# A change to a kernel

A Trainium2 kernel in raw Bass. Each change is traced through the code before it is run; then its result is given, and at the end why.

## The inputs

From the reference program:

~~~python
D_MODEL = 1024
BATCH = 1
SEQ = 1024
DEPTH = 1
MIX_WIDTH = 2 * D_MODEL
HEAD_DIM = 128
GDN_HEADS = 6
MLSTM_HEADS = 6
MEM_HEADS = 4
GDN_W = GDN_HEADS * HEAD_DIM
MLSTM_W = MLSTM_HEADS * HEAD_DIM
MEM_W = MEM_HEADS * HEAD_DIM
N_MEM = 256
CONV_WIDTH = 4
CHUNK = 64
EPS = 1e-6
SPLITS = [GDN_W, GDN_W, GDN_W, GDN_HEADS, GDN_HEADS, GDN_W,
          MLSTM_W, MLSTM_W, MLSTM_W, MLSTM_HEADS, MLSTM_HEADS, MLSTM_W, MLSTM_W,
          MEM_W, MEM_W]
IN_COLS = 4 * GDN_W + 2 * GDN_HEADS + 5 * MLSTM_W + 2 * MLSTM_HEADS + 2 * MEM_W
kernel_name = 'hybrid_gdn_mlstm_memxattn_block'
_drawn_inputs = setup_inputs
def setup_inputs(seed: int = 0) -> dict:
    key = jax.random.key(seed)
    ks = jax.random.split(key, 16)
    f32 = jnp.float32
    nrm = jax.random.normal
    x = nrm(ks[0], (BATCH, SEQ, D_MODEL), f32)
    mem = nrm(ks[1], (BATCH, N_MEM, D_MODEL), f32)
    norm_g = 1.0 + 0.02 * nrm(ks[2], (DEPTH, D_MODEL), f32)
    w_in = nrm(ks[3], (DEPTH, D_MODEL, IN_COLS), f32) * D_MODEL ** -0.5
    conv_w = nrm(ks[4], (DEPTH, CONV_WIDTH, 3 * GDN_W), f32) * CONV_WIDTH ** -0.5
    gdn_a_log = jnp.log(jax.random.uniform(ks[5], (DEPTH, GDN_HEADS), f32, minval=1.0, maxval=16.0))
    dt = jnp.exp(jax.random.uniform(ks[6], (DEPTH, GDN_HEADS), f32,
                                    minval=math_log(1e-3), maxval=math_log(1e-1)))
    gdn_dt_bias = dt + jnp.log(-jnp.expm1(-dt))
    gdn_norm_g = 1.0 + 0.02 * nrm(ks[7], (DEPTH, HEAD_DIM), f32)
    mlstm_i_bias = 0.1 * nrm(ks[8], (DEPTH, MLSTM_HEADS), f32)
    mlstm_f_bias = jax.random.uniform(ks[9], (DEPTH, MLSTM_HEADS), f32, minval=3.0, maxval=6.0)
    mlstm_norm_g = 1.0 + 0.02 * nrm(ks[10], (DEPTH, MLSTM_HEADS, HEAD_DIM), f32)
    mem_norm_g = 1.0 + 0.02 * nrm(ks[11], (DEPTH, D_MODEL), f32)
    w_mem_kv = nrm(ks[12], (DEPTH, D_MODEL, 2 * MEM_W), f32) * D_MODEL ** -0.5
    w_out = nrm(ks[13], (DEPTH, MIX_WIDTH, D_MODEL), f32) * MIX_WIDTH ** -0.5
    final_norm_g = 1.0 + 0.02 * nrm(ks[14], (D_MODEL,), f32)
    return {'x': x, 'mem': mem, 'norm_g': norm_g, 'w_in': w_in, 'conv_w': conv_w,
            'gdn_a_log': gdn_a_log, 'gdn_dt_bias': gdn_dt_bias, 'gdn_norm_g': gdn_norm_g,
            'mlstm_i_bias': mlstm_i_bias, 'mlstm_f_bias': mlstm_f_bias, 'mlstm_norm_g': mlstm_norm_g,
            'mem_norm_g': mem_norm_g, 'w_mem_kv': w_mem_kv, 'w_out': w_out,
            'final_norm_g': final_norm_g}
def setup_inputs(seed=0):
    import zlib
    import numpy as np
    out = dict(_drawn_inputs(seed))
    spreads = {}
    factors = {'norm_g': 2.989,
     'gdn_a_log': 3.04,
     'gdn_norm_g': 136.571,
     'mlstm_i_bias': 64.0,
     'mlstm_norm_g': 149.86,
     'mem_norm_g': 36.602,
     'final_norm_g': 23.864}
    for name, (base, spread) in spreads.items():
        noise = np.random.default_rng([zlib.crc32(name.encode()), seed]).standard_normal(out[name].shape)
        drawn = base * np.exp(spread * noise) if base else spread * noise
        out[name] = __import__('jax').numpy.asarray(drawn.astype(out[name].dtype))
    for name, factor in factors.items():
        out[name] = (out[name] * factor).astype(out[name].dtype)
    return out
~~~

## The kernel

This version passes the check below. Parts that the changes do not touch are left out, as marked.

~~~python
from contextlib import ExitStack
import concourse.bass as bass
import numpy as np
from concourse import mybir
F32 = mybir.dt.float32
F32R = mybir.dt.float32r
ALU = mybir.AluOpType
ACT = mybir.ActivationFunctionType
AX = mybir.AxisListType
P = 128
D_MODEL = 1024
SEQ = 1024
N_MEM = 256
MIX = 2 * D_MODEL
KT = D_MODEL // P
NC = SEQ // P
HALF = 512
GH, MH, XH = 6, 6, 4
HEADS = GH + MH + XH
GW, MW, XW = GH * P, MH * P, XH * P
EPS = 1e-6
# ... lines 22 to 25 left out
GDN, MLSTM, MEM = range(3)
BLOCKS = {GDN: [G_Q, G_K, G_V, G_Z], MLSTM: [M_Q, M_K, M_V, M_O, M_Z], MEM: [X_Q, X_Z]}
SLOTS = {GDN: [0, 1, 0, 1], MLSTM: [0, 1, 2, 0, 1], MEM: [0, 1]}
TERMS = 3
UNIT = KT * TERMS
LEVELS = 7
R_GA, R_MF, R_GB, R_MI = 0, 32, 64, 96
T_G, T_E, T_F, T_L, T_X, T_NE, NTAB = 0, 1, 2, 3, 4, 5, 6
PAST = 3
def uses(slot, head, block):
    kind, h = head
    n = SLOTS[kind][:block + 1].count(slot)
    if slot == 2:
        return 1 + h + n
    return {GDN: 2 * h, MLSTM: 2 * GH + 2 * h, MEM: 2 * GH + 2 * MH + h}[kind] + n + KV_USES
KV_USES = 4
UNITS = {GDN: 8, MLSTM: 10, MEM: 4}
def units_before(head):
    kind, h = head
# ... lines 45 to 60 stand in the diff
            s += [f"r{c}", f"y{c}", f"s{c}"]
        return s + ["turn"]
# ... lines 63 to 65 left out
def plan(kind, nxt):
    total = UNITS[nxt] * UNIT if nxt is not None else 0
    fill, done, out = dict(FILL[kind]), 0, {}
    for s in order(kind):
        done = min(total, done + fill[s])
        out[s] = done
    out["end"] = total
    return out
class Steps:
    def __init__(self, eng, sem, base=0):
        self.eng, self.sem, self.base, self.n = eng, sem, base, 0
    def done(self, ins):
        self.n += 1
        ins.then_inc(self.sem, 1)
        self.eng.wait_ge(self.sem, self.base + self.n)
def build(nc, x, mem, norm_g, w_in, conv_w, a_log, dt_bias, gdn_g, i_bias, f_bias, mlstm_g,
          mem_g, w_kv, w_out, final_g, out, mixed):
    ctx = ExitStack()
    with ctx:
# ... lines 85 to 93 left out
        def flat(t):
            return t[:, :, :, :].rearrange("p a b c -> p (a b c)")
        def over(ap, n):
            return ap.unsqueeze(2).broadcast_to([P, ap.shape[1], n])
        def each(ap, n):
            return ap.unsqueeze(1).broadcast_to([P, n, ap.shape[1]])
        ident = sb("ident", [P, P])
        upper = sb("upper", [P, P])
# ... lines 102 to 105 left out
        minus_half = sb("minus_half", [P, 16])
# ... lines 107 to 111 left out
        ht = sb("ht", [P, NTAB, NC])
        hguard = sb("hguard", [P, NC])
# ... lines 114 to 117 left out
        sm = sb("sm", [P, 12, 16])
        state = sb("state", [P, P + 1])
# ... lines 120 to 129 left out
        w_raw = [sb(f"w_raw{s}", [P, KT, P]) for s in range(3)]
        w_hi = [sb(f"w_hi{s}", [P, KT, P], F32R) for s in range(3)]
        w_lo = [sb(f"w_lo{s}", [P, KT, P], F32R) for s in range(3)]
        raw = sb("raw", [P, 5, PAST + SEQ])
        work_at = place[0]
        qk = sb("qk", [P, NC, 2, P])
        vt = sb("vt", [P, SEQ])
        sz = sb("sz", [P, SEQ])
        gu = sb("gu", [P, NC, P])
        dd = sb("dd", [P, NC, 2, P])
        pair = sb("pair", [P, NC, 2, P])
# ... lines 141 to 144 left out
        xx = [sb(f"xx{i}", [P, NC, P]) for i in range(2)]
        fk = sb("fk", [P, NC, P])
        nv = sb("nv", [P, NC, P])
# ... lines 148 to 151 left out
        num_den = sb("num_den", [P, NC, P + 1], offset=xx_at)
# ... lines 153 to 192 left out
        S = {n: sem(n) for n in names}
        w_loaded = [sem(f"w_loaded{s}") for s in range(3)]
        w_hi_done = [sem(f"w_hi_done{s}") for s in range(3)]
# ... lines 196 to 198 left out
        TILES = [(mem, 0), (mem, 1)] + [(x, t) for t in range(NC)]
# ... lines 200 to 280 left out
        def _(pool):
            def split_hi(slot, n, loaded, free):
                pool.wait_ge(w_loaded[slot], loaded)
                if free is not None:
                    pool.wait_ge(S["unit_done"], free)
                plain()
                pool.tensor_copy(w_hi[slot][:, :, :], w_raw[slot][:, :, :]).then_inc(w_hi_done[slot], 1)
            def plain():
                pool.sem_inc(S["pool_turn"], 1)
# ... lines 290 to 316 left out
            pool.memset(raw[:, 0:3, 0:PAST], 0.0).then_inc(S["consts"], 1)
            for i in range(2 + NC):
# ... lines 319 to 323 left out
                if 1 <= i <= 2 * XH:
                    b = i - 1
                    split_hi(b % 2, b // 2 + 1, 16 * (b // 2 + 1), b - 1 if b >= 2 else None)
# ... lines 327 to 395 stand in the diff
                plain()
                pool.tensor_copy(qk[:, :, 1, :], raw[:, 0, PAST:].rearrange("p (c t) -> p c t", c=NC))\
# ... lines 398 to 400 left out
                pool.wait_ge(S["m_tab"], h + 1)
                pool.tensor_tensor(gu[:, :, :], each(upper[:, :], NC), over(ht[:, T_G, :], P), ALU.mult)\
# ... lines 403 to 423 stand in the diff
                pool.tensor_copy(hkv[:, 1, :], kv[:, bass.ds(h + XH, 1), :].rearrange("p a m -> p (a m)"))\
                    .then_inc(S["x_kv"], 1)
# ... lines 426 to 444 stand in the diff
                    pool.wait_ge(S[f"o_load{j}"], 16 * (i + 1))
                    pool.tensor_copy(wo_hi[j][:, i, :], wo_raw[j][:, :]).then_inc(S[f"o_hi{j}"], 1)
            for t in range(NC):
                pool.wait_ge(S["o_ms"], t + 1)
                pool.tensor_tensor(sm[:, 1, 0:1], sm[:, 0, 0:1], minus_half[:, 0:1], ALU.pow).then_inc(S["o_rs"], 1)
        @block.scalar
        def _(act):
            def unit_copy(head, u, free):
                act.wait_ge(S["unit_done"], units_before(head) + u + 1)
                b, half = u // 2, u % 2
                if half == 0:
# ... lines 456 to 465 stand in the diff
                    act.wait_ge(S[f"x_loaded{i % 2}"], 16 * (i // 2 + 1))
                    if i:
# ... lines 468 to 507 left out
                .then_inc(S["gate_exp"], 1)
            act.wait_ge(S["gate_sum"], 1)
# ... lines 510 to 534 stand in the diff
                    advance(nxt, st, cum[f"r{c}"], free)
                    if c:
                        act.wait_ge(S["g_qs"], 7 * h + c)
                        if c > 2:
# ... lines 539 to 544 stand in the diff
            def mlstm(h, nxt):
                cum, st = plan(MLSTM, nxt and nxt[0]), [0]
                def free(b):
# ... lines 548 to 553 left out
                act.wait_ge(S["head_done"], h + GH + 1)
                act.wait_ge(S["unit_out"], units_before((MLSTM, h)) + 10)
                act.activation(vt[:, :], raw[:, 3, PAST:], ACT.Sigmoid).then_inc(S["m_sig"], 1)
# ... lines 557 to 563 left out
                for half in range(2):
                    act.wait_ge(S["m_o"], 2 * h + half + 1)
                    act.activation(flat(pair)[:, SEQ + half * HALF:SEQ + (half + 1) * HALF], ps[:, 2 + half, :], ACT.Copy)\
                        .then_inc(S["m_sg"], 1)
                for c in range(NC):
                    advance(nxt, st, cum[f"c{c}"], free)
                    if c:
                        act.wait_ge(S["m_qc"], 7 * h + c)
                        if c > 2:
# ... lines 573 to 582 stand in the diff
                        act.wait_ge(S["x_q"], h + 1)
                act.wait_ge(S["head_done"], h + GH + MH + 1)
# ... lines 585 to 591 stand in the diff
                    act.activation(flat(dd)[:, c * N_MEM:(c + 1) * N_MEM], ps[:, 2 + c // 2, (c % 2) * N_MEM:(c % 2 + 1) * N_MEM],
# ... lines 593 to 605 stand in the diff
                gdn(h, (GDN, h + 1))
            gdn(GH - 1, (MLSTM, 0))
# ... lines 608 to 616 stand in the diff
                    act.wait_ge(S["o_mx"], 16 * (t + 1))
                    if t >= 2:
                        act.wait_ge(S["o_ps"], 2 * (t - 1))
                    act.activation(mx_hi[t % 2][:, :, :], mx_raw[:, :, :], ACT.Copy).then_inc(S["o_mhi"], 1)
                if t:
                    act.wait_ge(S["o_y"], 2 * t)
                    act.activation(y_sq[:, :], y[:, :], ACT.Square, accum_out=sm[:, 2, 0:1]).then_inc(S["o_sq"], 1)
        @block.vector
        def _(dve):
            def split_lo(slot, n):
                dve.wait_ge(w_hi_done[slot], n)
                dve.tensor_tensor(w_lo[slot][:, :, :], w_raw[slot][:, :, :], w_hi[slot][:, :, :].bitcast(F32),
                                  ALU.subtract).then_inc(w_split[slot], 1)
            def advance(nxt, st, upto, more=True):
                while (st[0] + 1) * UNIT <= upto:
                    u = st[0]
                    st[0] += 1
                    slot = SLOTS[nxt[0]][u // 2]
                    if u % 2 and slot < 2 and more:
                        split_lo(slot, uses(slot, nxt, u // 2) + 1)
# ... lines 637 to 701 left out
            dve.tensor_scalar(tab[:, :, T_NE, :], tab[:, :, T_E, :], -1.0, None, ALU.mult).then_inc(S["head_done"], 1)
            dve.wait_ge(S["head_done"], 1)
            def finish(H, ot, base, gain):
                dve.wait_ge(S["mix_stored"], 16 * (H + 1))
                for half in range(2):
                    cols = slice(half * HALF, (half + 1) * HALF)
                    dve.wait_ge(ot, base + half + 1)
                    if gain is None:
                        ins = dve.tensor_tensor(mix[:, cols], ps[:, 2 + half, :], sz[:, cols], ALU.mult)
                    else:
# ... lines 712 to 721 stand in the diff
                dve.tensor_copy(ht[:, :, :], tab[:, bass.ds(h, 1), :, :].rearrange("p a k c -> p (a k) c"))\
                    .then_inc(S["g_tab"], 1)
                step.done(dve.tensor_copy(hconv[:, :], params[:, 0:72].rearrange("p (g h) -> p g h", h=GH)[:, :, bass.ds(h, 1)]
                                          .rearrange("p g a -> p (g a)")))
                dve.wait_ge(S["g_tab"], h + 1)
                for b, dst in enumerate((flat(pair)[:, 0:SEQ], flat(pair)[:, SEQ:],
                                         nv[:, :, :].rearrange("p c t -> p (c t)"))):
                    dve.wait_ge(S["unit_out"], units_before((GDN, h)) + 2 * b + 2)
                    step.done(dve.tensor_scalar(dst, raw[:, b, 0:SEQ], hconv[:, b:b + 1], None, ALU.mult))
                    for tap in range(1, 4):
                        ins = dve.scalar_tensor_tensor(out=dst, in0=raw[:, b, tap:tap + SEQ],
                                                       scalar=hconv[:, 3 * tap + b:3 * tap + b + 1], in1=dst,
                                                       op0=ALU.mult, op1=ALU.add)
# ... lines 735 to 742 stand in the diff
                dve.tensor_tensor(sm[:, 4, 0:NC], sums[:, :, 0], root[:, :, 0], ALU.mult)
# ... lines 744 to 750 stand in the diff
                    dve.tensor_tensor(pair[:, 2 * i:2 * i + 2, :, :].rearrange("p c two t -> p (c two t)"), ps[:, 2 + i, :],
                                      dd[:, 2 * i:2 * i + 2, :, :].rearrange("p c two t -> p (c two t)"), ALU.mult)\
                        .then_inc(S["g_pair"], 1)
                for half in range(2):
                    c4 = slice(4 * half, 4 * half + 4)
                    dve.wait_ge(S["g_kt"], 2 * h + half + 1)
                    dve.tensor_tensor(fk[:, c4, :], ps[:, 6 + half, :].rearrange("p (c t) -> p c t", c=4),
                                      over(ht[:, T_F, c4], P), ALU.mult).then_inc(S["g_fk"], 1)
                for half in range(2):
                    c4 = slice(4 * half, 4 * half + 4)
                    dve.wait_ge(S["g_vt"], 2 * h + half + 1)
                    dve.tensor_tensor(nv[:, c4, :], ps[:, 2 + half, :].rearrange("p (c t) -> p c t", c=4),
# ... lines 763 to 769 stand in the diff
                    x_low = halves(xx[l % 2], l)[0]
# ... lines 771 to 774 left out
                    if l == 0:
                        dve.wait_ge(S["g_x"], 7 * h + 1)
                        dve.wait_ge(S["g_m0"], h + 1)
                        dve.tensor_tensor(m_low, x_low, m_low, ALU.add).then_inc(S["g_m"], 1)
                        continue
                    if l < LEVELS - 1:
                        dve.wait_ge(S["g_b"], 5 * h + l)
                        dve.tensor_tensor(m_low, packed(5, l), m_low, ALU.add).then_inc(S["g_m"], 1)
# ... lines 783 to 789 stand in the diff
                                                 in1=nv[:, c, :], op0=ALU.mult, op1=ALU.add).then_inc(S["g_r"], 1)
# ... lines 791 to 793 left out
                    if c < NC - 1:
# ... lines 795 to 797 left out
                        else:
                            ins = dve.scalar_tensor_tensor(out=state[:, 0:P], in0=state[:, 0:P], scalar=ht[:, T_L, c:c + 1],
# ... lines 800 to 802 left out
                    if c == 0:
                        ins = dve.tensor_copy(gu[:, 0, :], ps[:, 6, 0:P])
                    else:
# ... lines 806 to 826 stand in the diff
                dve.tensor_copy(hguard[:, :], guard[:, bass.ds(h, 1), :].rearrange("p a c -> p (a c)"))
                dve.tensor_copy(hnorm[:, :], params[:, bass.ds(h + 73, 1)])
                dve.tensor_copy(ht[:, :, :], tab[:, bass.ds(h + GH, 1), :, :].rearrange("p a k c -> p (a k) c"))\
                    .then_inc(S["m_tab"], 1)
                dve.wait_ge(S["m_tab"], h + 1)
                for half in range(2):
                    c4 = slice(4 * half, 4 * half + 4)
                    dve.wait_ge(S["m_v"], 2 * h + half + 1)
# ... lines 835 to 841 stand in the diff
                    dve.tensor_tensor(flat(pair)[:, half * HALF:(half + 1) * HALF], ps[:, 4 + half, :],
                                      flat(dd)[:, half * HALF:(half + 1) * HALF], ALU.mult).then_inc(S["m_pm"], 1)
                for half in range(2):
                    c4 = slice(4 * half, 4 * half + 4)
                    dve.wait_ge(S["m_k"], 2 * h + half + 1)
# ... lines 847 to 853 stand in the diff
                            ins = dve.tensor_copy(state[:, :], ps[:, 5, 0:P + 1])
                        else:
                            ins = dve.scalar_tensor_tensor(out=state[:, :], in0=state[:, :], scalar=ht[:, T_L, c:c + 1],
# ... lines 857 to 859 left out
                    if c == 0:
                        ins = dve.tensor_copy(num_den[:, 0, :], ps[:, 6, 0:P + 1])
                    else:
# ... lines 863 to 885 stand in the diff
            MEM_STEPS = 5
            def memory(h, nxt, more):
                cum, st = plan(MEM, nxt and nxt[0]), [0]
                step = Steps(dve, S["x_dve"], h * MEM_STEPS)
                dve.wait_ge(S["x_v"], h + 1)
                dve.tensor_copy(vm[:, :, :].rearrange("p a t -> p (a t)"), ps[:, 2, 0:2 * P]).then_inc(S["x_vm"], 1)
                for i in range(4):
                    dve.wait_ge(S["x_sc"], 4 * h + i + 1)
                    step.done(dve.tensor_reduce(sm[:, 0, 2 * i:2 * i + 2],
                                                ps[:, 2 + i, :].rearrange("p (c m) -> p c m", c=2), AX.X, ALU.max))
                    dve.tensor_scalar(sm[:, 1, 2 * i:2 * i + 2], sm[:, 0, 2 * i:2 * i + 2], -SCALE, None, ALU.mult)\
                        .then_inc(S["x_nb"], 1)
                if nxt is not None:
                    advance(nxt, st, cum["probs"], more)
                dve.wait_ge(S["x_p"], 8 * h + 8)
                step.done(dve.reciprocal(sm[:, 3, 0:NC], sm[:, 2, 0:NC]))
                probs = flat(dd).rearrange("p (c m) -> p c m", c=NC)
                dve.tensor_tensor(probs, probs, over(sm[:, 3, 0:NC], N_MEM), ALU.mult).then_inc(S["x_pn"], 1)
                assert step.n == MEM_STEPS, step.n
                finish(h + GH + MH, S["x_o"], 2 * h, None)
                if nxt is not None:
                    advance(nxt, st, cum["end"], more)
# ... lines 908 to 948 left out
        def _(pe):
# ... lines 950 to 953 left out
            def project(nxt, st, upto):
                kind = nxt[0]
                while st[0] < upto:
                    u, i = divmod(st[0], UNIT)
                    st[0] += 1
                    slot, half = SLOTS[kind][u // 2], u % 2
                    if i == 0:
                        if half == 0:
                            pe.wait_ge(w_split[slot], uses(slot, nxt, u // 2))
                        pe.wait_ge(S["unit_out"], units_before(nxt) + u - 1)
                    k, term = divmod(i, TERMS)
                    w, v = products(slot, xn_hi, xn_lo, slice(half * HALF, (half + 1) * HALF), k, term)
                    mm = pe.matmul(ps[:, half, :], w, v, start=(i == 0), stop=(i == UNIT - 1))
                    if i == UNIT - 1:
                        mm.then_inc(S["unit_done"], 1)
# ... lines 969 to 1014 left out
            def decay(gu_ready, out):
                pe.wait_ge(*gu_ready)
                for half in range(2):
# ... lines 1018 to 1041 stand in the diff
                    for c in (2 * i, 2 * i + 1):
                        mm = pe.matmul(ps[:, 2 + i, (c % 2) * 2 * P:(c % 2 + 1) * 2 * P], qk[:, c, 0, :],
# ... lines 1044 to 1046 left out
                for half in range(2):
                    pe.wait_ge(S["g_exp"], 2 * h + half + 1)
# ... lines 1049 to 1051 left out
                pe.wait_ge(S["g_silu"], 4 * h + 3)
# ... lines 1053 to 1087 left out
                for c in range(NC):
# ... lines 1089 to 1105 left out
                    if c < NC - 1:
                        pe.matmul(ps[:, 5, 0:P], fk[:, c, :], zed[:, c % 2, :], start=True, stop=True).then_inc(S["g_up"], 1)
                    if c >= 2:
                        pe.wait_ge(S["g_o"], 8 * h + c - 1)
# ... lines 1110 to 1116 stand in the diff
                project(nxt, st, cum["v"])
                pe.wait_ge(S["head_done"], h + GH + 1)
                pe.wait_ge(S["unit_out"], units_before((MLSTM, h)) + 6)
# ... lines 1120 to 1150 left out
                for c in range(NC):
# ... lines 1152 to 1161 left out
                    if c >= 2:
                        pe.wait_ge(S["m_nd"], 8 * h + c - 1)
# ... lines 1164 to 1170 stand in the diff
                if nxt is not None:
                    project(nxt, st, cum["v"])
# ... lines 1173 to 1250 left out
~~~

## The check

Each version is built for the chip and then run in the instruction-level simulator with its race detector on. The run must end, and the outputs must be finite and agree with the reference within bounds. A version can fail by a data race, a semaphore race, a deadlock, NaN or inf, wrong values, a read of memory that it has not written, or a refusal by the build. The simulator fills memory that was never written with NaN and refuses most reads of bytes that still belong to an earlier tile.

## Change 1, to the kernel above

~~~diff
--- before.py
+++ after.py
@@ -45,16 +45,16 @@
     return PRE_UNITS + {GDN: 8 * h, MLSTM: 8 * GH + 10 * h, MEM: 8 * GH + 10 * MH + 4 * h}[kind]
 PRE_UNITS = 2 * XH + 2
 FILL = {
-    GDN: [("sums", 56), ("decay", 8), ("pairs", 8)] + [(f"a{l}", 3) for l in range(LEVELS)]
+    GDN: [("decay", 32), ("sums", 48), ("pairs", 8)] + [(f"a{l}", 3) for l in range(LEVELS)]
          + [(f"b{l}", 3) for l in range(1, LEVELS)]
-         + [(s, 3) for c in range(NC) for s in (f"r{c}", f"y{c}", f"s{c}")] + [("turn", 8)],
+         + [(f"{s}{c}", n) for c in range(NC) for s, n in (("r", 3), ("y", 2), ("s", 2))] + [("turn", 9)],
     MLSTM: [("v", 16), ("decay", 16), ("pairs", 24), ("k", 16), ("o", 16)]
            + [(f"c{c}", 8) for c in range(NC)] + [("turn", 24)],
     MEM: [("v", 8), ("scores", 8), ("probs", 40), ("out", 24)],
 }
 def order(kind):
     if kind == GDN:
-        s = ["sums", "decay", "pairs", "a0"]
+        s = ["decay", "sums", "pairs", "a0"]
         for l in range(1, LEVELS):
             s += [f"a{l}", f"b{l}"]
         for c in range(NC):
@@ -327,69 +327,40 @@
             split_hi(2, 1, 64, None)
             for slot in range(2):
                 split_hi(slot, KV_USES + 1, 16 * (KV_USES + 1), 2 * XH - 1 + slot)
-            def advance_split(kind, h, nxt, more, state, upto):
-                while (state[0] + 1) * UNIT <= upto:
-                    u = state[0]
-                    state[0] += 1
-                    slot = SLOTS[nxt[0]][u // 2]
-                    if u % 2 and slot < 2 and more:
-                        n = uses(slot, nxt, u // 2) + 1
-                        split_hi(slot, n, n * 16, units_before(nxt) + u + 1)
             def start_split(nxt):
                 if nxt is not None and nxt[0] == MLSTM:
                     n = uses(2, nxt, 2)
                     split_hi(2, n, 48 + n * 16, units_before(nxt) - 4)
-            st = [0]
-            advance_split(None, None, (GDN, 0), True, st, UNITS[GDN] * UNIT)
             def gdn(h, nxt):
-                cum, st = plan(GDN, nxt and nxt[0]), [0]
-                T = T_G
-                pool.wait_ge(S["head_done"], h + 1)
+                pool.wait_ge(S["g_tab"], h + 1)
+                pool.tensor_tensor(gu[:, :, :], each(upper[:, :], NC), over(ht[:, T_G, :], P), ALU.mult)\
+                    .then_inc(S["g_gu"], 1)
                 start_split(nxt)
                 plain()
                 pool.memset(xx[0][:, :, :], 0.0).then_inc(S["g_xz"], 1)
                 pool.tensor_copy(minv[:, :, :], each(ident[:, :], NC)).then_inc(S["g_m0"], 1)
-                pool.wait_ge(S["g_tab"], h + 1)
-                pool.tensor_tensor(gu[:, :, :], each(upper[:, :], NC), over(ht[:, T_G, :], P), ALU.mult)\
-                    .then_inc(S["g_gu"], 1)
-                pool.wait_ge(S["g_silu"], 4 * h + 2)
-                pool.tensor_tensor(flat(dd), flat(qk), flat(qk), ALU.mult).then_inc(S["g_sq"], 1)
-                advance_split(GDN, h, nxt, True, st, cum["sums"])
                 pool.wait_ge(S["g_sse"], h + 1)
                 pool.tensor_tensor(sm[:, 1, :], sm[:, 0, :], minus_half[:, :], ALU.pow).then_inc(S["g_rk"], 1)
-                pool.wait_ge(S["g_exp"], 2 * h + 2)
-                pool.wait_ge(S["g_w"], h + 1)
-                pool.tensor_tensor(dd[:, :, 1, :], xx[1][:, :, :], each(upper[:, :], NC), ALU.mult)\
-                    .then_inc(S["pool_early"], 1)
-                pool.wait_ge(S["pool_early"], 2 * h + 1)
-                pool.tensor_tensor(dd[:, :, 0, :], dd[:, :, 1, :], over(sm[:, 2, 0:NC], P), ALU.mult)\
-                    .then_inc(S["g_dd"], 1)
+                pool.wait_ge(S["g_dd"], h + 1)
+                plain()
                 pool.memset(xx[1][:, :, :], 0.0).then_inc(S["g_xz"], 1)
-                advance_split(GDN, h, nxt, True, st, cum["pairs"])
                 pool.wait_ge(S["g_pair"], 4 * h + 4)
                 pool.tensor_tensor(minv_t[:, :, :], pair[:, :, 0, :], each(first_t[:, :], NC), ALU.mult)\
                     .then_inc(S["pool_early"], 1)
-                pool.wait_ge(S["pool_early"], 2 * h + 2)
+                pool.wait_ge(S["pool_early"], h + 1)
                 pool.tensor_tensor(minv_t[:, :, :], minv_t[:, :, :], each(ident[:, :], NC), ALU.add)\
                     .then_inc(S["g_mt0"], 1)
                 for l in range(2, LEVELS):
-                    advance_split(GDN, h, nxt, True, st, cum[f"b{l - 1}"])
                     pool.wait_ge(S["g_m"], 6 * h + l - 1)
                     if l > 2:
                         pool.wait_ge(S["g_mt"], 6 * h + l - 2)
                     plain()
                     pool.memset(xx[l % 2][:, :, :], 0.0).then_inc(S["g_xz"], 1)
-                for c in range(NC):
-                    advance_split(GDN, h, nxt, True, st, cum[f"s{c}"])
-                advance_split(GDN, h, nxt, True, st, cum["turn"])
-                pool.wait_ge(S["g_o"], 8 * h + 8)
-                pool.tensor_tensor(fk[:, :, :], gu[:, :, :], gu[:, :, :], ALU.mult).then_inc(S["g_osq"], 1)
-                pool.wait_ge(S["g_oms"], h + 1)
-                pool.tensor_tensor(sm[:, 6, 0:NC], sm[:, 5, 0:NC], minus_half[:, 0:NC], ALU.pow)\
-                    .then_inc(S["g_ors"], 1)
-                advance_split(GDN, h, nxt, True, st, cum["end"])
+                for half in range(2):
+                    c4 = slice(4 * half, 4 * half + 4)
+                    pool.wait_ge(S["g_oms"], 2 * h + half + 1)
+                    pool.tensor_tensor(sm[:, 6, c4], sm[:, 5, c4], minus_half[:, c4], ALU.pow).then_inc(S["g_ors"], 1)
             def mlstm(h, nxt):
-                cum, st = plan(MLSTM, nxt and nxt[0]), [0]
                 pool.wait_ge(S["head_done"], h + GH + 1)
                 start_split(nxt)
                 pool.wait_ge(S["unit_out"], units_before((MLSTM, h)) + 10)
@@ -403,21 +374,15 @@
                     .then_inc(S["m_gu"], 1)
                 pool.wait_ge(S["m_sig"], 2 * h + 2)
                 pool.tensor_tensor(sz[:, :], sz[:, :], raw[:, 4, PAST:], ALU.mult).then_inc(S["m_gate"], 1)
-                advance_split(MLSTM, h, nxt, True, st, cum["decay"])
                 pool.wait_ge(S["m_exp"], 2 * h + 2)
                 pool.tensor_tensor(dd[:, 0:4, :, :].rearrange("p a b t -> p (a b) t"),
                                    dd[:, 4:8, :, :].rearrange("p a b t -> p (a b) t"),
                                    each(upper[:, :], NC), ALU.mult).then_inc(S["m_dd"], 1)
-                for s in ["pairs", "k", "o"] + [f"c{c}" for c in range(NC)] + ["turn"]:
-                    advance_split(MLSTM, h, nxt, True, st, cum[s])
-                pool.wait_ge(S["m_h"], h + 1)
-                pool.tensor_tensor(fk[:, :, :], nv[:, :, :], nv[:, :, :], ALU.mult).then_inc(S["m_hsq"], 1)
-                pool.wait_ge(S["m_ms"], h + 1)
-                pool.tensor_tensor(sm[:, 6, 0:NC], sm[:, 5, 0:NC], minus_half[:, 0:NC], ALU.pow)\
-                    .then_inc(S["m_rs"], 1)
-                advance_split(MLSTM, h, nxt, True, st, cum["end"])
-            def memory(h, nxt, more):
-                cum, st = plan(MEM, nxt and nxt[0]), [0]
+                for half in range(2):
+                    c4 = slice(4 * half, 4 * half + 4)
+                    pool.wait_ge(S["m_ms"], 2 * h + half + 1)
+                    pool.tensor_tensor(sm[:, 6, c4], sm[:, 5, c4], minus_half[:, c4], ALU.pow).then_inc(S["m_rs"], 1)
+            def memory(h):
                 pool.wait_ge(S["head_done"], h + GH + MH + 1)
                 plain()
                 pool.tensor_copy(hkv[:, 0, :], kv[:, bass.ds(h, 1), :].rearrange("p a m -> p (a m)"))
@@ -426,19 +391,14 @@
                 pool.wait_ge(S["unit_out"], units_before((MEM, h)) + 2)
                 plain()
                 pool.tensor_copy(vt[:, :], raw[:, 0, PAST:]).then_inc(S["x_q"], 1)
-                if nxt is not None:
-                    advance_split(MEM, h, nxt, more, st, cum["out"])
-                    advance_split(MEM, h, nxt, more, st, cum["end"])
             with pool.Fori(0, GH - 1) as h:
                 gdn(h, (GDN, h + 1))
             gdn(GH - 1, (MLSTM, 0))
             with pool.Fori(0, MH - 1) as h:
                 mlstm(h, (MLSTM, h + 1))
             mlstm(MH - 1, (MEM, 0))
-            with pool.Fori(0, XH - 2) as h:
-                memory(h, (MEM, h + 1), True)
-            memory(XH - 2, (MEM, XH - 1), False)
-            memory(XH - 1, None, False)
+            with pool.Fori(0, XH) as h:
+                memory(h)
             pool.wait_ge(S["head_done"], HEADS + 1)
             for i in range(KT):
                 for j in range(2):
@@ -456,10 +416,16 @@
                     free(b)
                 act.activation(raw[:, b, PAST + half * HALF:PAST + (half + 1) * HALF], ps[:, half, :], ACT.Copy)\
                     .then_inc(S["unit_out"], 1)
-            def advance(nxt, st, upto, free):
+            def advance(nxt, st, upto, free, more=True):
                 while (st[0] + 1) * UNIT <= upto:
-                    unit_copy(nxt, st[0], free)
+                    u = st[0]
                     st[0] += 1
+                    unit_copy(nxt, u, free)
+                    slot = SLOTS[nxt[0]][u // 2]
+                    if u % 2 and slot < 2 and more:
+                        n = uses(slot, nxt, u // 2) + 1
+                        act.wait_ge(w_loaded[slot], 16 * n)
+                        act.activation(w_hi[slot][:, :, :], w_raw[slot][:, :, :], ACT.Copy).then_inc(w_hi_done[slot], 1)
             early = Steps(act, S["early_act"])
             for i in range(2 + NC + 1):
                 if i < 2 + NC:
@@ -510,25 +476,31 @@
             act.activation(tab[:, :, T_E:T_L + 1, :].rearrange("p h k c -> p k h c"),
                            ps[:, 7, 0:3 * 96].rearrange("p (k h c) -> p k h c", k=3, h=GH + MH), ACT.Exp)\
                 .then_inc(S["gate_exp"], 1)
+            dd_spare = flat(dd)[:, SEQ:].rearrange("p (c t) -> p c t", c=NC)
+            def squares(ready, base, src, spare, c, out):
+                act.wait_ge(ready, base + c + 1)
+                act.activation(spare[:, c, :], src[:, c, :], ACT.Square, accum_out=sm[:, 8, c:c + 1]).then_inc(out, 1)
             def gdn(h, nxt):
                 cum, st = plan(GDN, nxt and nxt[0]), [0]
                 def free(b):
                     if b < 3:
                         act.wait_ge(S["g_conv"], 3 * h + b + 1)
                 act.wait_ge(S["head_done"], h + 1)
-                for b, (src, dst) in enumerate(((flat(pair)[:, 0:SEQ], qk[:, :, 1, :]), (flat(pair)[:, SEQ:], qk[:, :, 0, :]),
-                                                (nv[:, :, :], vt[:, :].rearrange("p (c t) -> p c t", c=NC)))):
+                for b, (src, dst) in enumerate(((flat(pair)[:, 0:SEQ], qk[:, :, 1, :]), (flat(pair)[:, SEQ:], qk[:, :, 0, :]))):
                     act.wait_ge(S["g_conv"], 3 * h + b + 1)
-                    s3 = src if b == 2 else src.rearrange("p (c t) -> p c t", c=NC)
-                    act.activation(dst, s3, ACT.Silu).then_inc(S["g_silu"], 1)
-                act.wait_ge(S["unit_out"], units_before((GDN, h)) + 8)
-                act.activation(sz[:, :], raw[:, 3, PAST:], ACT.Silu).then_inc(S["g_silu"], 1)
-                advance(nxt, st, cum["decay"], free)
+                    act.activation(dst, src.rearrange("p (c t) -> p c t", c=NC), ACT.Silu).then_inc(S["g_silu"], 1)
+                    act.wait_ge(S["g_silu"], 4 * h + b + 1)
+                    act.activation(dd[:, :, 1 - b, :], dst, ACT.Square).then_inc(S["g_sq"], 1)
+                    advance(nxt, st, min(2 * (b + 1) * UNIT, cum["sums"]), free)
                 for half in range(2):
                     act.wait_ge(S["g_decay"], 2 * h + half + 1)
                     act.activation(xx[1][:, 4 * half:4 * half + 4, :],
                                    ps[:, 6 + half, :].rearrange("p (c t) -> p c t", c=4), ACT.Exp)\
                         .then_inc(S["g_exp"], 1)
+                act.wait_ge(S["g_conv"], 3 * h + 3)
+                act.activation(vt[:, :].rearrange("p (c t) -> p c t", c=NC), nv[:, :, :], ACT.Silu).then_inc(S["g_silu"], 1)
+                act.wait_ge(S["unit_out"], units_before((GDN, h)) + 8)
+                act.activation(sz[:, :], raw[:, 3, PAST:], ACT.Silu).then_inc(S["g_silu"], 1)
                 for l in range(1, LEVELS):
                     advance(nxt, st, cum[f"b{l}"], free)
                 for c in range(NC):
@@ -539,6 +511,8 @@
                             act.wait_ge(S["g_o"], 8 * h + c - 1)
                         act.activation(carried[:, c % 2, 0:P], ps[:, 3, 0:P], ACT.Copy, scale=ht[:, T_E, c:c + 1])\
                             .then_inc(S["g_cq"], 1)
+                        squares(S["g_o"], 8 * h, gu, xx[0], c - 1, S["g_osq"])
+                squares(S["g_o"], 8 * h, gu, xx[0], NC - 1, S["g_osq"])
                 advance(nxt, st, cum["end"], free)
                 act.wait_ge(S["head_done"], h + 2)
                 act.dma_start(mixed[bass.ds(h * P, P), :], mix[:, :]).then_inc(S["mix_stored"], 16)
@@ -573,10 +547,15 @@
                             act.wait_ge(S["m_nd"], 8 * h + c - 1)
                         act.activation(carried[:, c % 2, :], ps[:, 3, 0:P + 1], ACT.Copy, scale=ht[:, T_E, c:c + 1])\
                             .then_inc(S["m_cq"], 1)
+                    if c == 5:
+                        for i in range(4):
+                            squares(S["m_h"], 8 * h, nv, dd_spare, i, S["m_hsq"])
+                for i in range(4, NC):
+                    squares(S["m_h"], 8 * h, nv, dd_spare, i, S["m_hsq"])
                 advance(nxt, st, cum["end"], free)
                 act.wait_ge(S["head_done"], h + GH + 2)
                 act.dma_start(mixed[bass.ds(h * P + GW, P), :], mix[:, :]).then_inc(S["mix_stored"], 16)
-            def memory(h, nxt):
+            def memory(h, nxt, more):
                 cum, st = plan(MEM, nxt and nxt[0]), [0]
                 def free(b):
                     if b == 0:
@@ -585,7 +564,7 @@
                 act.wait_ge(S["unit_out"], units_before((MEM, h)) + 4)
                 act.activation(sz[:, :], raw[:, 1, PAST:], ACT.Silu).then_inc(S["x_silu"], 1)
                 if nxt is not None:
-                    advance(nxt, st, cum["scores"], free)
+                    advance(nxt, st, cum["scores"], free, more)
                 for c in range(NC):
                     act.wait_ge(S["x_sc"], 4 * h + c // 2 + 1)
                     act.wait_ge(S["x_nb"], 4 * h + c // 2 + 1)
@@ -593,13 +572,13 @@
                                    ACT.Exp, scale=SCALE, bias=sm[:, 1, c:c + 1], accum_out=sm[:, 2, c:c + 1])\
                         .then_inc(S["x_p"], 1)
                 if nxt is not None:
-                    advance(nxt, st, cum["probs"], free)
+                    advance(nxt, st, cum["probs"], free, more)
                 for q in range(4):
                     act.wait_ge(S["x_pt"], 4 * h + q + 1)
                     act.activation(flat(pair)[:, q * HALF:(q + 1) * HALF], ps[:, 4 + q, :], ACT.Copy)\
                         .then_inc(S["x_ptc"], 1)
                 if nxt is not None:
-                    advance(nxt, st, cum["end"], free)
+                    advance(nxt, st, cum["end"], free, more)
                 act.wait_ge(S["head_done"], h + GH + MH + 2)
                 act.dma_start(mixed[bass.ds(h * P + GW + MW, P), :], mix[:, :]).then_inc(S["mix_stored"], 16)
             with act.Fori(0, GH - 1) as h:
@@ -608,9 +587,10 @@
             with act.Fori(0, MH - 1) as h:
                 mlstm(h, (MLSTM, h + 1))
             mlstm(MH - 1, (MEM, 0))
-            with act.Fori(0, XH - 1) as h:
-                memory(h, (MEM, h + 1))
-            memory(XH - 1, None)
+            with act.Fori(0, XH - 2) as h:
+                memory(h, (MEM, h + 1), True)
+            memory(XH - 2, (MEM, XH - 1), False)
+            memory(XH - 1, None, False)
             act.wait_ge(S["mix_stored"], 16 * (HEADS + 1))
             for t in range(NC + 1):
                 if t < NC:
@@ -712,10 +692,21 @@
                         ins = dve.scalar_tensor_tensor(out=mix[:, cols], in0=ps[:, 2 + half, :], scalar=gain,
                                                        in1=sz[:, cols], op0=ALU.mult, op1=ALU.mult)
                 ins.then_inc(S["head_done"], 1)
-            GDN_STEPS = 15
+            GDN_STEPS = 18
+            LAG = 12
             def gdn(h, nxt):
                 cum, st = plan(GDN, nxt and nxt[0]), [0]
                 step = Steps(dve, S["g_dve"], h * GDN_STEPS)
+                def mean_square(half):
+                    c4 = slice(4 * half, 4 * half + 4)
+                    dve.wait_ge(S["g_osq"], 8 * h + 4 * half + 4)
+                    step.done(dve.tensor_tensor(sm[:, 9, c4], sm[:, 9, c4], sm[:, 8, c4], ALU.mult))
+                    dve.tensor_scalar(sm[:, 5, c4], sm[:, 9, c4], 1.0 / P, EPS, ALU.mult, ALU.add).then_inc(S["g_oms"], 1)
+                def normalise(half):
+                    c4 = slice(4 * half, 4 * half + 4)
+                    dve.wait_ge(S["g_ors"], 2 * h + half + 1)
+                    step.done(dve.tensor_tensor(sm[:, 10, c4], sm[:, 6, c4], sm[:, 7, c4], ALU.mult))
+                    dve.tensor_tensor(fk[:, c4, :], gu[:, c4, :], over(sm[:, 10, c4], P), ALU.mult).then_inc(S["g_og"], 1)
                 if nxt[0] == MLSTM:
                     split_lo(2, uses(2, nxt, 2))
                 dve.wait_ge(S["head_done"], h + 1)
@@ -735,8 +726,13 @@
                         if tap < 3:
                             step.done(ins)
                     ins.then_inc(S["g_conv"], 1)
+                advance(nxt, st, cum["sums"])
                 dve.wait_ge(S["g_ss"], h + 1)
                 dve.tensor_scalar(sm[:, 0, :], ps[:, 2, 0:16], EPS, None, ALU.add).then_inc(S["g_sse"], 1)
+                for half in range(2):
+                    c4 = slice(4 * half, 4 * half + 4)
+                    dve.wait_ge(S["g_exp"], 2 * h + half + 1)
+                    step.done(dve.tensor_tensor(dd[:, c4, 1, :], xx[1][:, c4, :], each(upper[:, :], 4), ALU.mult))
                 dve.wait_ge(S["g_rk"], h + 1)
                 root = sm[:, 1, :].rearrange("p (c two) -> p c two", two=2)
                 sums = sm[:, 0, :].rearrange("p (c two) -> p c two", two=2)
@@ -744,7 +740,9 @@
                 dve.tensor_scalar(sm[:, 7, 0:NC], root[:, :, 1], SCALE, None, ALU.mult)
                 step.done(dve.tensor_tensor(sm[:, 3, 0:NC], root[:, :, 0], root[:, :, 0], ALU.mult))
                 dve.tensor_tensor(sm[:, 2, 0:NC], sm[:, 3, 0:NC], ht[:, T_X, :], ALU.mult).then_inc(S["g_w"], 1)
-                advance(nxt, st, cum["pairs"])
+                step.done(dve.tensor_tensor(sm[:, 9, 0:NC], sm[:, 7, 0:NC], sm[:, 7, 0:NC], ALU.mult))
+                dve.wait_ge(S["g_w"], h + 1)
+                dve.tensor_tensor(dd[:, :, 0, :], dd[:, :, 1, :], over(sm[:, 2, 0:NC], P), ALU.mult).then_inc(S["g_dd"], 1)
                 dve.wait_ge(S["g_dd"], h + 1)
                 for i in range(4):
                     dve.wait_ge(S["g_kq"], 4 * h + i + 1)
@@ -763,7 +761,7 @@
                                       over(sm[:, 4, c4], P), ALU.mult).then_inc(S["g_nv"], 1)
                 for l in range(LEVELS):
                     if l:
-                        advance(nxt, st, cum[f"b{l}"])
+                        advance(nxt, st, cum[f"b{l}"] - LAG)
                     b = 1 << l
                     dve.wait_ge(S["g_a"], 7 * h + l + 1)
                     dve.wait_ge(S["g_xz"], 7 * h + l + 1)
@@ -783,7 +781,7 @@
                     dve.wait_ge(S["g_c"], 6 * h + l)
                     dve.tensor_tensor(mt_high, packed(6, l), mt_high, ALU.add).then_inc(S["g_mt"], 1)
                 for c in range(NC):
-                    advance(nxt, st, cum[f"r{c}"])
+                    advance(nxt, st, cum[f"r{c}"] - LAG)
                     if c:
                         dve.wait_ge(S["g_ks"], 7 * h + c)
                         dve.scalar_tensor_tensor(out=rhs[:, c % 2, :], in0=ps[:, 2, 0:P], scalar=ht[:, T_NE, c:c + 1],
@@ -806,21 +804,42 @@
                         dve.wait_ge(S["g_cq"], 7 * h + c)
                         ins = dve.tensor_tensor(gu[:, c, :], carried[:, c % 2, 0:P], ps[:, 6 + c % 2, 0:P], ALU.add)
                     ins.then_inc(S["g_o"], 1)
-                dve.wait_ge(S["g_osq"], h + 1)
-                step.done(dve.tensor_tensor(sm[:, 9, 0:NC], sm[:, 7, 0:NC], sm[:, 7, 0:NC], ALU.mult))
-                step.done(dve.tensor_reduce(sm[:, 8, 0:NC], fk[:, :, :], AX.X, ALU.add))
-                step.done(dve.tensor_tensor(sm[:, 9, 0:NC], sm[:, 9, 0:NC], sm[:, 8, 0:NC], ALU.mult))
-                dve.tensor_scalar(sm[:, 5, 0:NC], sm[:, 9, 0:NC], 1.0 / P, EPS, ALU.mult, ALU.add).then_inc(S["g_oms"], 1)
-                dve.wait_ge(S["g_ors"], h + 1)
-                step.done(dve.tensor_tensor(sm[:, 10, 0:NC], sm[:, 6, 0:NC], sm[:, 7, 0:NC], ALU.mult))
-                dve.tensor_tensor(fk[:, :, :], gu[:, :, :], over(sm[:, 10, 0:NC], P), ALU.mult).then_inc(S["g_og"], 1)
+                    if c == 5:
+                        mean_square(0)
+                    if c == 6:
+                        normalise(0)
+                mean_square(1)
+                normalise(1)
                 assert step.n == GDN_STEPS, step.n
                 finish(h, S["g_ot"], 2 * h, params[:, 72:73])
                 advance(nxt, st, cum["end"])
-            MLSTM_STEPS = 7
+            MLSTM_STEPS = 12
             def mlstm(h, nxt):
                 cum, st = plan(MLSTM, nxt and nxt[0]), [0]
                 step = Steps(dve, S["m_dve"], h * MLSTM_STEPS)
+                sg = flat(pair)[:, SEQ:].rearrange("p (c t) -> p c t", c=NC)
+                def gate(half):
+                    c4 = slice(4 * half, 4 * half + 4)
+                    dve.wait_ge(S["m_nd"], 8 * h + 4 * half + 4)
+                    den = num_den[:, c4, P]
+                    step.done(dve.scalar_tensor_tensor(out=sm[:, 0, c4], in0=den, scalar=-1.0, in1=den,
+                                                       op0=ALU.mult, op1=ALU.max))
+                    dve.wait_ge(S["m_sg"], 2 * h + 2)
+                    for c in range(4 * half, 4 * half + 4):
+                        dve.tensor_tensor(nv[:, c, :], num_den[:, c, 0:P], sg[:, c, :], ALU.mult).then_inc(S["m_h"], 1)
+                    step.done(dve.tensor_tensor(sm[:, 1, c4], sm[:, 0, c4], hguard[:, c4], ALU.max))
+                    step.done(dve.reciprocal(sm[:, 7, c4], sm[:, 1, c4]))
+                    step.done(dve.tensor_tensor(sm[:, 9, c4], sm[:, 7, c4], sm[:, 7, c4], ALU.mult))
+                def mean_square(half):
+                    c4 = slice(4 * half, 4 * half + 4)
+                    dve.wait_ge(S["m_hsq"], 8 * h + 4 * half + 4)
+                    step.done(dve.tensor_tensor(sm[:, 9, c4], sm[:, 9, c4], sm[:, 8, c4], ALU.mult))
+                    dve.tensor_scalar(sm[:, 5, c4], sm[:, 9, c4], 1.0 / P, EPS, ALU.mult, ALU.add).then_inc(S["m_ms"], 1)
+                def normalise(half):
+                    c4 = slice(4 * half, 4 * half + 4)
+                    dve.wait_ge(S["m_rs"], 2 * h + half + 1)
+                    step.done(dve.tensor_tensor(sm[:, 10, c4], sm[:, 6, c4], sm[:, 7, c4], ALU.mult))
+                    dve.tensor_tensor(fk[:, c4, :], nv[:, c4, :], over(sm[:, 10, c4], P), ALU.mult).then_inc(S["m_og"], 1)
                 if nxt[0] == MLSTM:
                     split_lo(2, uses(2, nxt, 2))
                 dve.wait_ge(S["head_done"], h + GH + 1)
@@ -835,7 +854,7 @@
                     dve.tensor_tensor(v_ext[:, c4, 0:P], ps[:, 2 + half, :].rearrange("p (c t) -> p c t", c=4),
                                       over(ht[:, T_X, c4], P), ALU.mult).then_inc(S["m_ve"], 1)
                 dve.tensor_copy(v_ext[:, :, P], ht[:, T_X, :]).then_inc(S["m_ve"], 1)
-                advance(nxt, st, cum["pairs"])
+                advance(nxt, st, cum["pairs"] - LAG)
                 dve.wait_ge(S["m_dd"], h + 1)
                 for half in range(2):
                     dve.wait_ge(S["m_pair"], 2 * h + half + 1)
@@ -847,7 +866,7 @@
                     dve.tensor_tensor(fk[:, c4, :], ps[:, 6 + half, :].rearrange("p (c t) -> p c t", c=4),
                                       over(ht[:, T_F, c4], P), ALU.mult).then_inc(S["m_fk"], 1)
                 for c in range(NC):
-                    advance(nxt, st, cum[f"c{c}"])
+                    advance(nxt, st, cum[f"c{c}"] - LAG)
                     if c < NC - 1:
                         dve.wait_ge(S["m_up"], 7 * h + c + 1)
                         if c == 0:
@@ -863,23 +882,15 @@
                         dve.wait_ge(S["m_cq"], 7 * h + c)
                         ins = dve.tensor_tensor(num_den[:, c, :], carried[:, c % 2, :], ps[:, 6 + c % 2, 0:P + 1], ALU.add)
                     ins.then_inc(S["m_nd"], 1)
-                dve.wait_ge(S["m_nd"], 8 * h + 8)
-                den = num_den[:, :, P]
-                step.done(dve.scalar_tensor_tensor(out=sm[:, 0, 0:NC], in0=den, scalar=-1.0, in1=den,
-                                                   op0=ALU.mult, op1=ALU.max))
-                step.done(dve.tensor_tensor(sm[:, 1, 0:NC], sm[:, 0, 0:NC], hguard[:, :], ALU.max))
-                dve.wait_ge(S["m_sg"], 2 * h + 2)
-                dve.tensor_tensor(nv[:, :, :], num_den[:, :, 0:P],
-                                  flat(pair)[:, SEQ:].rearrange("p (c t) -> p c t", c=NC), ALU.mult).then_inc(S["m_h"], 1)
-                step.done(dve.reciprocal(sm[:, 7, 0:NC], sm[:, 1, 0:NC]))
-                step.done(dve.tensor_tensor(sm[:, 9, 0:NC], sm[:, 7, 0:NC], sm[:, 7, 0:NC], ALU.mult))
-                dve.wait_ge(S["m_hsq"], h + 1)
-                step.done(dve.tensor_reduce(sm[:, 8, 0:NC], fk[:, :, :], AX.X, ALU.add))
-                step.done(dve.tensor_tensor(sm[:, 9, 0:NC], sm[:, 9, 0:NC], sm[:, 8, 0:NC], ALU.mult))
-                dve.tensor_scalar(sm[:, 5, 0:NC], sm[:, 9, 0:NC], 1.0 / P, EPS, ALU.mult, ALU.add).then_inc(S["m_ms"], 1)
-                dve.wait_ge(S["m_rs"], h + 1)
-                step.done(dve.tensor_tensor(sm[:, 10, 0:NC], sm[:, 6, 0:NC], sm[:, 7, 0:NC], ALU.mult))
-                dve.tensor_tensor(fk[:, :, :], nv[:, :, :], over(sm[:, 10, 0:NC], P), ALU.mult).then_inc(S["m_og"], 1)
+                    if c == 4:
+                        gate(0)
+                    if c == 5:
+                        mean_square(0)
+                    if c == 6:
+                        normalise(0)
+                gate(1)
+                mean_square(1)
+                normalise(1)
                 assert step.n == MLSTM_STEPS, step.n
                 finish(h + GH, S["m_ot"], 2 * h, hnorm[:, 0:1])
                 advance(nxt, st, cum["end"])
@@ -1018,24 +1029,24 @@
                     pe.matmul(ps[:, 6 + half, :], later[:, :],
                               gu[:, 4 * half:4 * half + 4, :].rearrange("p c t -> p (c t)"), start=True, stop=True)\
                         .then_inc(out, 1)
-            def turn(og, ot):
-                pe.wait_ge(*og)
-                for half in range(2):
+            def turn(og, h, ot):
+                for half in range(2):
+                    pe.wait_ge(og, 2 * h + half + 1)
                     for c in range(4 * half, 4 * half + 4):
                         mm = pe.transpose(ps[:, 2 + half, (c % 4) * P:(c % 4 + 1) * P], fk[:, c, :], ident[:, :])
                     mm.then_inc(ot, 1)
             def gdn(h, nxt):
                 cum, st = plan(GDN, nxt and nxt[0]), [0]
                 sq = dd
+                project(nxt, st, cum["decay"])
+                decay((S["g_gu"], h + 1), S["g_decay"])
                 project(nxt, st, cum["sums"])
-                pe.wait_ge(S["g_sq"], h + 1)
+                pe.wait_ge(S["g_sq"], 2 * h + 2)
                 for c in range(NC):
                     for r in range(2):
                         mm = pe.matmul(ps[:, 2, 2 * c + r:2 * c + r + 1], sq[:, c, r, :], ones[:, 0:1],
                                        start=(c == 0 and r == 0), stop=(c == NC - 1 and r == 1), skip_group_check=True)
                 mm.then_inc(S["g_ss"], 1)
-                project(nxt, st, cum["decay"])
-                decay((S["g_gu"], h + 1), S["g_decay"])
                 project(nxt, st, cum["pairs"])
                 pe.wait_ge(S["g_sse"], h + 1)
                 for i in range(4):
@@ -1110,7 +1121,7 @@
                     pe.matmul(ps[:, 6 + c % 2, 0:P], pair[:, c, 1, :], zed[:, c % 2, :], start=True, stop=True)\
                         .then_inc(S["g_att"], 1)
                 project(nxt, st, cum["turn"])
-                turn((S["g_og"], h + 1), S["g_ot"])
+                turn(S["g_og"], h, S["g_ot"])
                 project(nxt, st, cum["end"])
             def mlstm(h, nxt):
                 cum, st = plan(MLSTM, nxt and nxt[0]), [0]
@@ -1164,7 +1175,7 @@
                     pe.matmul(ps[:, 6 + c % 2, 0:P + 1], flat(pair)[:, c * P:(c + 1) * P], v_ext[:, c, :],
                               start=True, stop=True).then_inc(S["m_pv"], 1)
                 project(nxt, st, cum["turn"])
-                turn((S["m_og"], h + 1), S["m_ot"])
+                turn(S["m_og"], h, S["m_ot"])
                 project(nxt, st, cum["end"])
             def memory(h, nxt):
                 cum, st = plan(MEM, nxt and nxt[0]), [0]
~~~

### Trace

1. Hunks in order.
   - FILL/order: GDN puts "decay" (32) before "sums" (48); the per-chunk fills become 3, 2, 2 and turn becomes 9.
   - Pool: loses `advance_split`. `gdn` now opens with the `g_tab` wait and the `gu` product, then `start_split`, then the memsets of `xx`. The dd products and squares leave; `pool_early` falls to one per head; the `g_ors`/`m_rs` pow is done in halves. `memory` loses its splits.
   - ACT: `advance` now also writes `w_hi` for slots 0 and 1. It gains `squares` into `xx[0]`/`dd_spare` with sums in `sm[:, 8]`, Square into dd, and the `more` flag.
   - DVE: takes the two dd products, LAG 12, `mean_square`/`normalise`/`gate` in halves, and step counts 18 and 12.
   - PE: decay moves before sums; `g_sq` is waited at 2h+2; `turn` waits per half and writes banks 2 and 3.

2. FILL. GDN totals 32+48+8+21+18+56+9 = 192 = 8·24. That equals the projection for a GDN successor, so everything is issued by "turn". For the successor (MLSTM, 0) the total is 240 and `out["end"] = total` covers the rest.

3. Step counts. GDN has hconv 1, conv 3·3 = 9, the two dd halves 2, `sm[:, 3]` 1, `sm[:, 9]` 1, `mean_square` 2 and `normalise` 2, which is 18. MLSTM has gate 4·2, `mean_square` 2 and `normalise` 2, which is 12. Both asserts hold.

4. Pool `gdn`, the moved first wait. New order: `pool.wait_ge(S["g_tab"], h + 1)`, the `gu` product, then `start_split(nxt)`. Old order: `head_done` h+1, then `start_split`, with `g_tab` only later. Does anything DVE does before its `g_tab` increment need `start_split`?
   - DVE `gdn` runs `if nxt[0] == MLSTM: split_lo(2, uses(2, nxt, 2))`, then `dve.wait_ge(S["head_done"], h + 1)`, and later the `ht` copy with `.then_inc(S["g_tab"], 1)`.
   - `split_lo` begins `dve.wait_ge(w_hi_done[slot], n)`.
   - For trips h = 0..4 of `Fori(0, GH - 1)`, `nxt` is `(GDN, h + 1)`. Both `start_split` and this `split_lo` are skipped, so `g_tab` reaches 1..5 and the pool follows.

5. The last GDN head, `gdn(GH - 1, (MLSTM, 0))`, h = 5.
   - `uses(2, (MLSTM, 0), 2)`: `SLOTS[MLSTM][:3].count(2)` = 1, so the result is 1 + 0 + 1 = 2. DVE waits for `w_hi_done[2] >= 2`.
   - The printed increments of `w_hi_done[2]` are the pool's preamble `split_hi(2, 1, 64, None)`, giving 1, and `start_split`, giving 2 here.
   - ACT's new code is guarded by `slot < 2`, so it never touches slot 2.
   - `g_tab` stands at 5 after five heads. The pool waits for 6 before `start_split`. The sixth increment is on DVE, behind the `split_lo` that waits for `start_split`.
   - Each queue is in order and a wait at its head blocks what follows. The pool waits for DVE and DVE waits for the pool.

6. Could a left-out line break the cycle? It would have to raise `w_hi_done[2]` or `g_tab` once more. The numbering `n = uses(...)` with the load threshold `48 + n * 16` (64 at n = 1, 80 at n = 2) gives one split per use of slot 2, and the printed preamble split is use 1. An additional increment of `w_hi_done[2]` would let `split_lo` read before its split. Nothing printed supplies one.
   - In the old order the pool waited only on `head_done` ≥ 6, raised by DVE's `finish` of head 4. It then split without needing `g_tab`, so the old code was live at this place.

7. MLSTM's pool function still starts with `head_done` h+GH+1 and then `start_split`, so its `split_lo` is served. The cycle is specific to the last GDN head.

8. Do heads 0..4 meet a fault earlier? First the ACT weight copy. `unit_copy` waits `unit_done` for the odd unit, so PE has finished with that slot's `w_hi`. Then ACT waits `w_loaded` and copies; `split_lo` follows on `w_hi_done`.
   - Cumulative counts: sums 80, b1 97, b5 121, r2 144, r6 172, turn 192.
   - PE starts u = 4 at 96, inside b1. It needs the slot-0 split behind u = 1, which DVE does at `advance(nxt, st, cum["sums"])` after ACT's first advance to 48.
   - It starts u = 6 past 144. The slot-1 split behind u = 3 comes on DVE at l = 3, where 109-12 = 97.
   - ACT's u = 3 copy needs only PE's b1 work. No cycle appears in these trips.

9. dd. ACT's Square writes both planes, `g_sq` reaches 2h+2, PE sums them and raises `g_ss`. DVE waits `g_ss` before overwriting `dd[:, c4, 1, :]` after `g_exp`. `xx[1]` is cleared only after `g_dd`, which follows DVE's read. These are ordered.

10. Late GDN trips. ACT at c = 4 squares chunk 3 after `g_o` 8h+4. DVE's `mean_square(0)` at c = 5 waits `g_osq` 8h+4, and it has already needed `g_cq` for c = 5, which ACT issued after that square. The pool then answers `g_oms` 2h+1 with `g_ors`.
   - `xx[0]` as scratch: its last level is l = 6, and DVE's `g_c` wait there precedes every `g_o`.
   - `turn` half 0 writes bank 2 once DVE's c = 7 read feeds `rhs`, which PE's last chunk should consume through `zed`. Those PE lines are left out, so this is not certified. Half 1 writes bank 3 after `g_og` 2h+2, which follows the last `g_cq`.

11. MLSTM halves. DVE's `gate(0)` at c = 4 raises `m_h` four times; ACT squares them at c = 5 after its `m_cq`; DVE waits `m_hsq` 8h+4 at c = 5. This is live, but lies beyond the blocked point.

12. Weighing. The cycle at the sixth GDN head holds on every schedule: pool at `g_tab` >= 6, DVE at `w_hi_done[2] >= 2`. Nothing printed before it shows a race or wrong operand. PE and ACT would stall behind DVE's missing `g_conv`. The forecast is a run that stops in deadlock.

Verdict before the run: it deadlocks (chance of passing: 3 in 100).

### Result

The version deadlocked.

~~~text
DeadlockException: Deadlock detected!
simulate(): machine quiescent with 46 timeline(s) still parked — deadlock:
  core 0 I-1079: parked on SemWait { wait: SyncWait { sync_type: semaphore, id: 131, ant_name: Some("g_conv"), wait_mode: sem_ge_imm, wait_value: Some(16), wait_reg: None }, receive_overhead_ns: 8 }
  core 0 I-2114: parked on SemWait { wait: SyncWait { sync_type: semaphore, id: 242, ant_name: Some("w_hi_done2"), wait_mode: sem_ge_imm, wait_value: Some(2), wait_reg: None }, receive_overhead_ns: 7 }
  core 0 I-4132: parked on SemWait { wait: SyncWait { sync_type: semaphore, id: 134, ant_name: Some("g_gu"), wait_mode: sem_ge_imm, wait_value: Some(6), wait_reg: None }, receive_overhead_ns: 29 }
[cut]
~~~

## Trying a fix

Step 5 found this cycle at the last GDN head. I-2114 is its DVE end, `w_hi_done2` >= 2; I-1079 waits for `g_conv` 3·5+1 = 16 and I-4132 for `g_gu` 5+1 = 6, both downstream. `start_split` must precede the pool's `g_tab` wait.

~~~diff
--- before.py
+++ after.py
@@ -333,8 +333,9 @@
                     split_hi(2, n, 48 + n * 16, units_before(nxt) - 4)
             def gdn(h, nxt):
+                pool.wait_ge(S["head_done"], h + 1)
+                start_split(nxt)
                 pool.wait_ge(S["g_tab"], h + 1)
                 pool.tensor_tensor(gu[:, :, :], each(upper[:, :], NC), over(ht[:, T_G, :], P), ALU.mult)\
                     .then_inc(S["g_gu"], 1)
-                start_split(nxt)
                 plain()
                 pool.memset(xx[0][:, :, :], 0.0).then_inc(S["g_xz"], 1)
~~~

The pool now splits slot 2 after `head_done` 6, which DVE's `finish` of head 4 raises before its `split_lo`, so the cycle is gone. No count changes: one split, the same `plain` order, and `gu` still behind `g_tab`. The risk is a second fault behind the first: the MLSTM halves and the MEM weight copies on ACT have not yet run. Their printed waits appear live, which outweighs the left-out lines. Chance of passing: 84 in 100.

The patched version passed the check.

The run confirms the cure: `start_split` comes before the `g_tab` wait, and the race detector found nothing in the MLSTM and MEM heads, which the run of change 1 had not reached; the patched version was not run on a chip. In the sixth GDN head the change gives up `gu` as the Pool's first work, since the split now precedes it. The restored `head_done` wait is not proven necessary, as no run tested the reorder without it.

## Why change 1 failed

The deciding rule comes from the code: two in-order queues deadlock when each waits for an increment that the other issues only behind its own wait, and nothing else supplies either increment. In the passing kernel the Pool waited only for `head_done` before `start_split`, and DVE's `finish` of the previous head raises that ahead of its own `split_lo`. The Trainium skill's page on TensorE calls the VectorE and GpSimd queues strict FIFO, so a chip would hang too (not run).

The trace in hindsight. The forecast before the first run was right, by the real cause. Steps 4 and 5 decided it: the moved `g_tab` wait set against `split_lo` at h = 5.

One false statement: step 12, "PE and ACT would stall behind DVE's missing `g_conv`". PE is parked on `g_gu`, which the Pool owes; only ACT's wait is on `g_conv`. This does not touch the verdict.

Step 6 rested partly on left-out Pool lines; the wait on `w_hi_done2` that stayed parked settles that no other increment came. Step 10 left the bank 2 order of `turn` open, because PE lines are left out. The patched version keeps that code and passed the race detector, which settles it for the simulator only. Steps 9 to 11 named no second fault, and the patched version's pass bears that out.

To carry over. When a change moves a wait ahead of work on one engine, list what that engine now signals later, and check whether the engine that owes the awaited increment waits for one of those signals first, directly or through another engine. Do this for the peeled last head too, whose guarded lines the earlier trips skip.
